# A change to a kernel

A Trainium2 kernel in Tile. Each change is traced through the code before it is run; then its result is given, and at the end why.

## The inputs

From the reference program:

~~~python
D_MODEL = 1024
BATCH = 1
SEQ = 256
DEPTH = 1
HEAD_DIM = 128
MOBA_HEADS = 6
MOBA_BLOCK = 256
MOBA_TOPK = 3
MOBA_QCHUNK = 32
GMLP_GROUPS = 6
GMLP_GROUP_DIM = 128
GMLP_CHUNK = 128
XATTN_HEADS = 4
MEM_LEN = 256
ROPE_THETA = 500000.0
ROT_DIM = HEAD_DIM // 4
EPS = 1e-6
A_WIDTH = MOBA_HEADS * HEAD_DIM
B_WIDTH = GMLP_GROUPS * GMLP_GROUP_DIM
C_WIDTH = XATTN_HEADS * HEAD_DIM
IN_SPLITS = (A_WIDTH, A_WIDTH, A_WIDTH, A_WIDTH, B_WIDTH, B_WIDTH, B_WIDTH, C_WIDTH, C_WIDTH, D_MODEL, D_MODEL, D_MODEL)
IN_WIDTH = 4 * A_WIDTH + 3 * B_WIDTH + 2 * C_WIDTH + 3 * D_MODEL
kernel_name = "hybrid_moba_gmlp_xattn_gated_layer"
_drawn_inputs = setup_inputs
def setup_inputs(seed: int = 0) -> dict:
    key = jax.random.key(seed)
    ks = jax.random.split(key, 16)
    f32 = jnp.float32
    def nrm(k, shape, fan_in):
        return jax.random.normal(k, shape, f32) * (fan_in ** -0.5)
    def gain(k, shape):
        return 1.0 + 0.1 * jax.random.normal(k, shape, f32)
    return {
        "x": jax.random.normal(ks[0], (BATCH, SEQ, D_MODEL), f32),
        "mem": jax.random.normal(ks[1], (BATCH, MEM_LEN, D_MODEL), f32),
        "norm_g": gain(ks[2], (DEPTH, D_MODEL)),
        "mem_norm_g": gain(ks[3], (DEPTH, D_MODEL)),
        "final_norm_g": gain(ks[4], (D_MODEL,)),
        "w_in": nrm(ks[5], (DEPTH, D_MODEL, IN_WIDTH), D_MODEL),
        "w_mem_kv": nrm(ks[6], (DEPTH, D_MODEL, 2 * C_WIDTH), D_MODEL),
        "gmlp_ln_g": gain(ks[7], (DEPTH, B_WIDTH)),
        "w_spatial": nrm(ks[8], (DEPTH, GMLP_GROUPS, GMLP_CHUNK, GMLP_CHUNK), GMLP_CHUNK),
        "b_spatial": gain(ks[9], (DEPTH, GMLP_GROUPS, GMLP_CHUNK)),
        "w_branch_a": nrm(ks[10], (DEPTH, A_WIDTH, D_MODEL), A_WIDTH),
        "w_branch_b": nrm(ks[11], (DEPTH, B_WIDTH, D_MODEL), B_WIDTH),
        "w_branch_c": nrm(ks[12], (DEPTH, C_WIDTH, D_MODEL), C_WIDTH),
        "w_out": nrm(ks[13], (DEPTH, D_MODEL, D_MODEL), D_MODEL),
    }
def setup_inputs(seed=0):
    import zlib
    import numpy as np
    out = dict(_drawn_inputs(seed))
    spreads = {}
    factors = {'mem_norm_g': 8.0, 'gmlp_ln_g': 2.676, 'b_spatial': 4.25}
    for name, (base, spread) in spreads.items():
        noise = np.random.default_rng([zlib.crc32(name.encode()), seed]).standard_normal(out[name].shape)
        drawn = base * np.exp(spread * noise) if base else spread * noise
        out[name] = __import__('jax').numpy.asarray(drawn.astype(out[name].dtype))
    for name, factor in factors.items():
        out[name] = (out[name] * factor).astype(out[name].dtype)
    return out
~~~

## The kernel

This version passes the check below. Parts that the changes do not touch are left out, as marked.

~~~python
from contextlib import ExitStack
import numpy as np
import concourse.bass as bass
import concourse.tile as tile
from concourse import mybir
from concourse._compat import with_exitstack
from concourse.masks import make_identity
F32 = mybir.dt.float32
F32R = mybir.dt.float32r
BF16 = mybir.dt.bfloat16
AF = mybir.ActivationFunctionType
OP = mybir.AluOpType
AX = mybir.AxisListType
PSUM = bass.MemoryType.PSUM
D = 1024
S = 256
KD = D // 128
HA, GB, HC = 6, 6, 4
AW, BW, CW = 768, 768, 512
EPS = 1e-6
SCALE = 128 ** -0.5
NEG = -3.0e38
CH = 1024
# ... lines 24 to 37 stand in the diff
PLAN = plan()
PE, DVE, ACT, POOL, QUEUE = range(5)
class Units:
    def __init__(self, start, ahead, margin):
        self.t, self.ahead, self.margin = [start] * 5, ahead, margin
        self.todo, self.end = [], {}
    def add(self, name, e, us, fn, after=(), first=False, wait=0.0, due=10 ** 6):
        self.todo.insert(0 if first else len(self.todo), (name, e, us, fn, tuple(after), wait, due))
    def chain(self, name, *parts, after=(), due=10 ** 6, first=False):
        for i, (e, us, fn) in enumerate(parts):
            n = name if i == len(parts) - 1 else f"{name}.{i}"
            self.add(n, e, us, fn, after, due=due[i] if isinstance(due, list) else due, first=first)
            after = [n]
    def run(self, e, us, ready=0.0):
        self.t[e] = max(self.t[e], ready) + us
        if e == POOL:
            self.t[DVE] += 0.4 * us
        return self.t[e]
    def ready(self, after):
        return max([self.end[a] for a in after], default=0.0) + 0.1
    def fits(self, u, i, pe, now):
        name, e, us, fn, after, wait, due = u
# ... lines 60 to 68 left out
    def slot(self, i, pe):
        now, u = self.t[PE], True
        while u:
            if pe:
                now = self.t[PE]
            u = next((u for u in self.todo if self.fits(u, i, pe, now)), None)
            if u:
                self.todo.remove(u)
                name, e, us, fn, after, wait, due = u
                at = self.ready(after)
# ... lines 79 to 85 stand in the diff
    act = ctx.enter_context(tc.tile_pool(name="act", bufs=1))
    wts = ctx.enter_context(tc.tile_pool(name="wts", bufs=1))
    work = ctx.enter_context(tc.tile_pool(name="work", bufs=2))
    psum = ctx.enter_context(tc.tile_pool(name="psum", bufs=1, space=PSUM))
    V = {}
    def slot_tile(name, shape, tag, dt=F32):
        V[name] = act.tile(shape, dt, name=name, tag=tag)
        return V[name]
    def pair(name, tag, n):
        t = slot_tile(name, [128, n, 2, S], tag, F32R)
        V[name + "h"], V[name + "l"] = t[:, :, 0, :], t[:, :, 1, :]
        return V[name + "h"], V[name + "l"]
    def bank():
        return psum.tile([128, 512], F32, name="aux", tag="aux", bufs=4)
    def acc_bank():
        return psum.tile([128, 512], F32, name="acc", tag="acc", bufs=4)
# ... lines 102 to 105 left out
    RAW, SPL, LEAD = 3, 4, 3
    raw, hi, lo = {}, {}, {}
    def raw_alloc(j):
        raw[j] = wts.tile([128, PIECE], F32, name="raw", tag="raw", bufs=RAW)
    def load_part(j, a, b):
        src = bass.AP(tensor=w.tensor, offset=w.offset + j * 128 * PIECE + a, ap=[[PIECE, 128], [1, b - a]])
        nc.sync.dma_start(raw[j][:, a:b], src)
    def load(j):
        raw_alloc(j)
        parts = 2 if 20 <= j < 31 else 1
        for i in range(parts):
            load_part(j, i * PIECE // parts, (i + 1) * PIECE // parts)
    def split_alloc(c):
        hi[c] = wts.tile([128, CH], F32R, name="hi", tag="hi", bufs=SPL)
        lo[c] = wts.tile([128, CH], F32R, name="lo", tag="lo", bufs=SPL)
# ... lines 121 to 131 left out
    def split2(src, dh, dl):
        nc.scalar.activation(dh, src, AF.Copy)
        nc.vector.tensor_tensor(dl, src, dh.bitcast(F32), OP.subtract)
    XW = S + 512
    st = [act.tile([128, NG + 4 * XW], F32, name="st0", tag="p1"), act.tile([128, 4 * XW], F32, name="st1", tag="p2")]
    gain = st[0][:, 0:NG]
    gains = const.tile([128, NG], F32, name="gains")
    def st_k(k, a, b):
        o = (NG if k < 4 else 0) + (k % 4) * XW
        return st[k // 4][:, o + a:o + b]
    def load_st(queue, k, a, b):
# ... lines 143 to 152 stand in the diff
        load_st(nc.sync, k, 0, b)
        if b < XW:
            load_st(nc.scalar, k, b, XW)
# ... lines 156 to 166 stand in the diff
    make_identity(nc, ident)
    nc.gpsimd.memset(eps, EPS)
    nc.gpsimd.tensor_copy(ones, nc.const_aps.tensor(1.0, (128, 128), F32))
    nc.scalar.preload_act_table(AF.Sqrt)
    warm = nc.const_aps.tensor(1.0, (128, 512), BF16)
# ... lines 172 to 178 stand in the diff
        return V["j" + name]
    rstd = const.tile([128, 2], F32, name="rstd")
    rstm = const.tile([128, 2], F32, name="rstm")
# ... lines 182 to 189 stand in the diff
            (DVE, 0.2, lambda: nc.vector.reciprocal(dst, rt))
    def rms_diag(r, name):
        bc["d" + name] = dg = work.tile([128, 2, 2, 128], F32R, name="dg", tag="jt", bufs=3)
        for t in range(2):
            nc.vector.tensor_scalar(dg[:, 0, t, :], ident, r[:, t:t + 1], None, op0=OP.mult)
            nc.vector.scalar_tensor_tensor(dg[:, 1, t, :], ident, r[:, t:t + 1], dg[:, 0, t, :].bitcast(F32),
                                           op0=OP.mult, op1=OP.subtract)
    def rms_bcast(name):
        bc["p" + name] = bank()
# ... lines 199 to 201 left out
    def rms_out(name):
        bc[name] = work.tile([128, S], F32, name="bc", tag="ssq", bufs=2)
        nc.scalar.activation(bc[name], bc["p" + name][:, 0:S], AF.Copy)
    def rms_all(name, r):
        return (DVE, 1.2, lambda: rms_diag(r, name)), (PE, 0.24, lambda: rms_bcast(name)), \
            (ACT, 0.4, lambda: rms_out(name))
    def gain_hi(src, g, dh):
        nc.scalar.activation(dh, src, AF.Copy, scale=g)
    def gain_lo(src, g, dh, dl):
        nc.vector.scalar_tensor_tensor(dl, src, g, dh.bitcast(F32), op0=OP.mult, op1=OP.subtract)
# ... lines 212 to 227 stand in the diff
    for name, g in PLAN:
        if name in TOK:
            chunks += [("tok", name, g * 512, 2 * i) for i in range(4)]
        else:
            chunks.append(("fea", name, g))
    n_in = len(chunks)
    for half in range(2):
        chunks += [("br", half, i) for i in range(KD)]
    n_br = len(chunks)
# ... lines 237 to 241 left out
    acc = {}
    U = Units(4.5, 2.5, 0.8)
    now = [0]
    def mm3(p, s_hi, s_lo, m_hi, m_lo, first, last):
        nc.tensor.matmul(p, s_hi, m_hi, start=first, stop=False)
        nc.tensor.matmul(p, s_hi, m_lo, start=False, stop=False)
        nc.tensor.matmul(p, s_lo, m_hi, start=False, stop=last)
    def scaled_lo(dl, p, f, dh):
        nc.vector.scalar_tensor_tensor(dl, p, f, dh.bitcast(F32), op0=OP.mult, op1=OP.subtract)
    def sub_lo(dl, p, dh):
        nc.vector.tensor_tensor(dl, p, dh.bitcast(F32), OP.subtract)
    def later(name, e, us, fn, *args, after=(), due=10 ** 6):
        U.add(name, e, us, lambda: fn(*args), after=list(after) + [f"c{now[0]}"], first=True, due=due)
# ... lines 255 to 269 stand in the diff
                                         wt[c][:, i * 512 + a:i * 512 + b], start=k + n == 0,
                                         stop=k == KD - 1 and n == len(parts) - 1)
                continue
            for t in range(2):
# ... lines 274 to 281 stand in the diff
                slot_tile(f"sigs{g}", [128, (1, 1, 3, 0, 0, 1)[g], 2, 512], ("sg0", "sg1", "p1", "", "", "p2")[g])
            sig[g] = V["sigs2"][:, g - 2] if 1 < g < 5 else V[f"sigs{g}"][:, 0]
            for t in range(2):
                nc.scalar.activation(sig[g][:, t, :], acc[name, o][t], AF.Sigmoid if g > 1 else AF.Copy)
                U.run(ACT, 0.62, U.end[f"c{c}"])
            if g < 2:
# ... lines 288 to 317 stand in the diff
        p = acc_bank()
        pa, pb = p[:, 0:S], p[:, S:2 * S]
        long = [(p, hi[c][:, hsl(k)], src[:, k].rearrange("p a s -> p (a s)")) for k in range(KD)]
        short = [(pa, lo[c][:, hsl(k)], src[:, k, 0, :]) for k in range(KD)]
        passes = long[:-1] + short + long[-1:]
        for i, (o, wt, m) in enumerate(passes):
            nc.tensor.matmul(o, wt, m, start=i == 0, stop=i == len(passes) - 1)
        def join(dst):
            nc.scalar.activation(dst, pa, AF.Copy)
            U.end[f"e{c}"] = U.run(ACT, 0.4, U.end[f"c{c}"])
            later(f"{name}{h}", DVE, 0.42, lambda: nc.vector.tensor_tensor(dst, dst, pb, OP.add), after=[f"e{c}"],
                  due=c + 1)
        if name in ("q", "k"):
            if name == "q" and h == 0:
# ... lines 332 to 354 stand in the diff
            join(V["ub"][:, h, :])
        elif name in ("ga", "gc"):
            if h == 0:
                slot_tile(name, [128, HA if name == "ga" else HC, S], name)
            join(V[name][:, h, :])
# ... lines 360 to 371 left out
    def setup_consts():
# ... lines 373 to 375 left out
        nc.gpsimd.affine_select(out=mask[:, 128:256], in_=mask[:, 128:256], pattern=[[-1, 128]], base=0,
                                channel_multiplier=1, compare_op=OP.is_ge, fill=NEG)
    def rows(a, n):
        return bass.AP(tensor=a.tensor, offset=a.offset, ap=[[0, 128], [1, n]])
    def setup_gmlp():
        nc.sync.dma_start(wsp, w_sp)
        nc.sync.dma_start(bsb.rearrange("p g t -> p (g t)"), rows(b_sp, BW))
        slot_tile("lng", [128, BW], "lng")
        nc.sync.dma_start(V["lng"], rows(ln_g, BW))
# ... lines 385 to 423 stand in the diff
    def rope_move(r, back):
        if r == 0 and not back:
            slot_tile("mid", [128, HC, 512], "xr")
        rows = V["mid"][:, HC - 1, 0:S]
        for i in range(4):
            part, own = rows[32 * i:32 * i + 32, :], V["qk"][0:32, 2 * r + i // 2, i % 2, :]
            nc.sync.dma_start(*((own, part) if back else (part, own)))
    def rope_pair(r):
        x, sh = (V["mid"][:, HC - 1, i * S:i * S + S] for i in range(2))
        nc.vector.stream_shuffle(sh, x, [(i + 16) % 32 for i in range(32)])
        nc.vector.tensor_tensor(sh, sh, trig[:, 1, :], OP.mult)
        nc.vector.tensor_tensor(x, x, trig[:, 0, :], OP.mult)
        nc.vector.tensor_tensor(x, x, sh, OP.add)
    def turn_rows(dst, src, a):
        for b in range(4):
            nc.vector.transpose(dst(slice(32 * b, 32 * b + 32), slice(32 * a, 32 * a + 32)),
                                src(slice(32 * a, 32 * a + 32), slice(32 * b, 32 * b + 32)))
    TURN = (2, 3)
    def transpose4(p, blocks):
        for j, src in enumerate(blocks):
            nc.tensor.transpose(p[:, hsl(j)], src, ident)
    ST = {}
    def softmax_max(mx):
        nm = work.tile([128, 2], F32, name="nm", tag="nm", bufs=4)
        nc.vector.tensor_scalar(nm, mx, -SCALE, None, op0=OP.mult)
        return nm
    def softmax_exp(kind, h):
        nm, srcs = ST[kind + "m", h]
        sm = work.tile([128, 2], F32, name="sm", tag="sm", bufs=4)
        p = work.tile([128, 512], F32, name="p", tag="p", bufs=3)
        off = [0, srcs[0].shape[-1], srcs[0].shape[-1] + srcs[1].shape[-1]]
        for t in range(2):
            nc.scalar.activation(p[:, off[t]:off[t + 1]], srcs[t], AF.Exp, bias=nm[:, t:t + 1], scale=SCALE,
                                 accum_out=sm[:, t:t + 1])
        ST[kind, h] = (p, sm, off)
    def softmax_sum(kind, h):
        ST[kind + "r", h] = work.tile([128, 2], F32, name="rc", tag="rc", bufs=3)
        nc.vector.reciprocal(ST[kind + "r", h], ST[kind, h][1])
    def softmax_norm(kind, h):
        p, _, off = ST[kind, h]
        for t in range(2):
            pt = p[:, off[t]:off[t + 1]]
            nc.scalar.activation(pt, pt, AF.Copy, scale=ST[kind + "r", h][:, t:t + 1])
    def a_split_hi(h):
        qk = V["qk"][:, h].rearrange("p a s -> p (a s)")[:, 128:512]
        qh, ql = (work.tile([128, 384], F32R, name=n, tag=n, bufs=2) for n in ("qh", "ql"))
        nc.scalar.activation(qh, qk, AF.Copy)
        ST["q", h] = (qk, qh, ql)
    def a_split_lo(h):
        qk, qh, ql = ST["q", h]
        sub_lo(ql, qk, qh)
    def a_scores(h):
        q = V["qk"][:, h]
        _, qh, ql = ST["q", h]
        ST["as", h] = ps = bank()
        nc.tensor.matmul(ps[:, 0:128], q[:, 0, 0:128], q[:, 1, 0:128], start=True, stop=True)
        mm3(ps[:, 128:384], qh[:, 0:128], ql[:, 0:128], qh[:, 128:384], ql[:, 128:384], True, True)
    def a_max(h):
        ps = ST["as", h]
        sc = work.tile([128, 384], F32, name="sc", tag="sc", bufs=2)
        mx = work.tile([128, 2], F32, name="mx", tag="mx", bufs=3)
        for t, (a, b) in enumerate(((0, 128), (128, 384))):
            m = mask[:, 128:256] if t == 0 else mask
            nc.vector.tensor_tensor_reduce(sc[:, a:b], ps[:, a:b], m, 1.0, NEG, OP.add, OP.max,
                                           mx[:, t:t + 1])
        ST["am", h] = (softmax_max(mx), (sc[:, 0:128], sc[:, 128:384]))
# ... lines 490 to 493 left out
    def p_lo(kind, h, n):
        ps, pth, ptl = ST[kind + "T", h]
        sub_lo(ptl[:, 0:n], ps[:, 0:n], pth[:, 0:n])
    def a_pT(h):
        p = ST["a", h][0]
        ST["ap", h] = bank()
        transpose4(ST["ap", h], [p[:, hsl(j)] for j in range(3)])
    def a_turn(h, a):
        p = ST["a", h][0][:, 0:384].rearrange("p (m s) -> p m s", m=3)
        ST["ap", h] = V["mid"][:, TURN.index(h), :]
        pt = ST["ap", h][:, 0:384].rearrange("p (m s) -> p m s", m=3)
        turn_rows(lambda r, s: pt[r, :, s], lambda r, s: p[r, :, s], a)
    def a_pT_out(h):
        ps = ST["ap", h]
        pth = p_tiles("a", h, ps)
        nc.scalar.activation(pth[:, 0:S], ps[:, 0:S], AF.Copy)
        if h in TURN:
            ST["a1", h] = ps[:, S:S + 128]
            return
        ST["a1", h] = work.tile([128, 128], F32, name="pt1", tag="pt1", bufs=2)
        nc.scalar.activation(ST["a1", h], ps[:, S:S + 128], AF.Copy)
    def a_pv(h):
        _, pth, ptl = ST["aT", h]
        v0 = V["v0"]
        ST["ao", h] = ps = bank()
        mm3(ps[:, 0:S], v0[:, 0, hsl(h)], v0[:, 1, hsl(h)], pth[:, 0:S], ptl[:, 0:S], True, False)
        nc.tensor.matmul(ps[:, 128:256], V["v1"][:, hsl(h)], ST["a1", h], start=False, stop=True)
    def a_out(h):
# ... lines 522 to 528 stand in the diff
    def ln_stats():
        for t in range(2):
            st = work.tile([128, 2, 6], F32, name="bst", tag="bst")
            for i in range(2):
                nc.vector.bn_stats(st[:, i, :], V["vb"][:, t, 384 * i:384 * (i + 1)])
            nc.vector.bn_aggr(lst[:, t, :], st)
    U.chain("lnr", (DVE, 2.4, ln_stats),
            (ACT, 0.3, lambda: nc.scalar.activation(lrt, lst[:, :, 1], AF.Sqrt, bias=eps, scale=1.0)),
# ... lines 537 to 572 stand in the diff
    def ln_gain(t):
        nc.gpsimd.tensor_tensor(V["vb"][:, t, :], V["vb"][:, t, :], V["lng"], OP.mult)
    def c_scores(h):
        cx = V["cx"]
        ST["cs", h] = ps = bank()
        for t in range(2):
            mm3(ps[:, t * S:(t + 1) * S], cx[:, 0, h, tsl(t)], V["qcl"][:, h, tsl(t)], cx[:, 1, h, :],
                V["mkl"][:, h, :], True, True)
    def c_max(h):
        ps = ST["cs", h]
        mx = work.tile([128, 2], F32, name="mx", tag="mx", bufs=3)
        nc.vector.tensor_reduce(mx, ps.rearrange("p (t k) -> p t k", t=2), axis=AX.X, op=OP.max)
        ST["cm", h] = (softmax_max(mx), (ps[:, 0:256], ps[:, 256:512]))
    def c_pT(h):
        p = ST["c", h][0]
        ST["cp", h] = bank()
# ... lines 589 to 595 stand in the diff
        ST["cp", h] = V["ct"][:, h, :]
    def c_pT_out(h):
        ps = ST["cp", h]
        nc.scalar.activation(p_tiles("c", h, ps), ps, AF.Copy)
    def c_pv(h):
        _, pth, ptl = ST["cT", h]
        mv = V["cx"][:, 2].rearrange("p (t a) b -> p t (a b)", t=2)
        ST["co", h] = ps = bank()
        for m in range(2):
            ms = slice(m * S, (m + 1) * S)
# ... lines 606 to 623 stand in the diff
              after=["exps"] + [f"{name}{i}" for i in range(n)])
    U.add("silu", None, 0, lambda: None, after=["gcs", "gas"] + [f"gbs{i}" for i in range(GB // 2)])
    for t in range(2):
        U.chain(f"lna{t}", (DVE, 1.1, lambda t=t: ln_centre(t)), (POOL, 2.0, lambda t=t: ln_gain(t)), after=["lnr", "gmlp", f"qsl{HA - 1}"])
    def mix_unit(i):
        ST["mp", i] = p = bank()
# ... lines 630 to 633 left out
                nc.tensor.matmul(pv[:, a, t, :], V["vb"][:, t, hsl(g)], wsp[:, g, :],
                                 start=True, stop=True)
# ... lines 636 to 643 left out
    def two_split(name, views, after, due=10 ** 6):
        def hi_part():
            src, dh, _ = views()
            nc.scalar.activation(dh, src, AF.Copy)
        def lo_part():
            src, dh, dl = views()
            nc.vector.tensor_tensor(dl, src, dh.bitcast(F32), OP.subtract)
        U.chain(name, (ACT, 0.6, hi_part), (DVE, 0.68, lo_part), after=after, due=due)
    def alloc(*specs):
        def fn():
            for s in specs:
# ... lines 655 to 661 stand in the diff
              after=[f"av{2 * i}", f"av{2 * i + 1}", "gas"])
        two_split(f"oaT{i}", lambda hs=hs: (V["qk"][:, hs, 0, :], V["ah"][:, hs, :], V["al"][:, hs, :]),
                  [f"ga_{i}", "oaTa"], due=sig2 - 2)
    U.add("ocTa", None, 0, alloc(("och", [128, HC, S], "och", F32R), ("ocl", [128, HC, S], "ocl", F32R)),
          after=[f"cs{h}" for h in range(HC)])
    for i in range(3):
        U.chain(f"mix{i}", (PE, 0.82, lambda i=i: mix_unit(i)), (DVE, 0.85, lambda i=i: mix_bias(i)),
                after=["lna0", "lna1", f"cp{HC - 1}"])
    for i in range(3):
        U.add(f"mg{i}", POOL, 1.6, lambda i=i: nc.gpsimd.tensor_tensor(
# ... lines 672 to 677 left out
    for i in range(3):
        hs = slice(2 * i, 2 * i + 2)
        two_split(f"obT{i}", lambda hs=hs: (V["ub"][:, hs, :], V["obh"][:, hs, :], V["obl"][:, hs, :]),
                  [f"mg{i}", "obTa"])
    for i in range(2):
        hs = slice(2 * i, 2 * i + 2)
# ... lines 684 to 687 left out
    U.add("fin", None, 0, load_fin, after=["oaT0", "oaT1", "oaT2"], wait=8.0)
    BR = [("a", k) for k in range(HA)] + [("b", k) for k in range(GB)] + [("c", k) for k in range(HC)]
    def y_units(half, i, after):
        k = slice(4 * half + 2 * i, 4 * half + 2 * i + 2)
        def turn():
# ... lines 693 to 697 left out
    def mm_br(c):
# ... lines 699 to 702 left out
        src = {"a": (V["ah"], V["al"], HA, 0), "b": (V["obh"], V["obl"], GB, 2),
               "c": (V["och"], V["ocl"], HC, 4)}
        for i in range(2):
            br, k = BR[2 * part + i]
            sh, sl, n, gi = src[br]
# ... lines 708 to 759 left out
    def out_store(t, n):
# ... lines 761 to 769 left out
        nc.scalar.activation(z[:, 512:768], z[:, 512:768], AF.Copy, scale=rf)
        nc.vector.scalar_tensor_tensor(z[:, 768:D], last, rf, V["fing"][:, 768:D], op0=OP.mult, op1=OP.mult)
        nc.sync.dma_start(out[:, t, 512:D], z[:, 512:D])
    for c in range(n_br + 4):
        now[0] = c
        if c == n_br:
            residual_parts()
        if c == n_br - 8:
            load_x()
        s = c + LEAD
# ... lines 780 to 786 stand in the diff
        U.end[f"c{c}"] = U.run(PE, 2.78 if kind == "fea" else 2.73, U.end.get(f"s{c}", 0.0))
        if kind == "tok":
            mm_tok(c)
        elif kind == "fea":
            mm_fea(c)
        elif kind == "br":
            mm_br(c)
        else:
            mm_out(c, 0)
            for a, b in (((0, 256), (256, 512)) if chunks[c][1] else ((0, 512),)):
                mm_out(c, 1, a, b)
        U.slot(c, True)
    assert not U.todo, [u[0] for u in U.todo]
# ... lines 800 to 823 left out
def kernel(x, mem, norm_g, mem_norm_g, final_norm_g, w_in, w_mem_kv, gmlp_ln_g, w_spatial, b_spatial,
# ... lines 825 to 827 left out
    def tr(a):
        return a[0].T.reshape(KD, 128, S).transpose(1, 0, 2)
    x, mem = np.asarray(x), np.asarray(mem)
# ... lines 831 to 833 left out
    for nm, n in (("qa", AW), ("ka", AW), ("va", AW), ("ga", AW), ("ub", BW), ("vb", BW), ("gb", BW),
                  ("qc", CW), ("gc", CW), ("ma", D), ("mb", D), ("mc", D)):
# ... lines 836 to 839 left out
    def fea(ms):
# ... lines 841 to 849 left out
    parts, two = [], []
    for name, g in PLAN:
        if name in TOK:
            parts.append(tok(cols[name][:, g * 512:(g + 1) * 512]))
        else:
            two.append(cols[name][:, g * 128:(g + 1) * 128])
            if len(two) == 2:
                parts.append(fea(two))
                two = []
    w = np.concatenate(parts + [br.reshape(-1), wo.reshape(-1)])
# ... lines 860 to 875 stand in the diff
        "w": w,
        "w_sp": np.ascontiguousarray(np.asarray(w_spatial)[0].transpose(2, 0, 1)),
        "b_sp": np.ascontiguousarray(np.asarray(b_spatial)[0]),
        "rope": np.ascontiguousarray(rope),
# ... lines 880 to 882 left out
    for nm, a in arrays.items():
        feed[f"in_{nm}_dram"] = a
        args.append(nc.dram_tensor(f"in_{nm}_dram", a.shape, mybir.dt.from_np(a.dtype), kind="ExternalInput").ap())
    args.append(nc.dram_tensor("out_0_dram", (128, 2, D), F32, kind="ExternalOutput").ap())
# ... lines 887 to 891 left out
~~~

## The check

Each version is built for the chip and then run in the instruction-level simulator with its race detector on. The run must end, and the outputs must be finite and agree with the reference within bounds. A version can fail by a data race, a semaphore race, a deadlock, NaN or inf, wrong values, a read of memory that it has not written, or a refusal by the build. The simulator fills memory that was never written with NaN and refuses most reads of bytes that still belong to an earlier tile. Tile gives a tile its slot at its first write; tiles of one tag take their slots in the order in which the code first writes them, while other ready work may be reordered; a deadlock over slots is found when the kernel is built.

## Change 1, to the kernel above

~~~diff
--- before.py
+++ after.py
@@ -24,14 +24,13 @@
 PIECE = 2 * CH
 NG = 2 * KD
 def plan():
-    p = [("vvb", g) for g in range(3)]
+    p = [("mv", 0)] + [("mk", h) for h in range(HC)] + [("vvb", g) for g in range(3)]
+    p += [("qc", h) for h in range(HC)]
     for r in range(3):
         p += [(n, h) for h in (2 * r, 2 * r + 1) for n in ("q", "k")]
-        p += ([("sig", 0)], [("gc", h) for h in range(HC)], [("ga", h) for h in range(4)])[r]
+        p += ([("sig", 0)], [("gc", h) for h in range(HC)], [("sig", 1)])[r]
         p += [("ub", 2 * r + i) for i in range(2)]
-    p += [(n, h) for n in ("qc", "mk") for h in range(HC)]
-    p += [("mv", 0), ("sig", 1)]
-    p += [("ga", h) for h in range(4, HA)]
+    p += [("ga", h) for h in range(HA)]
     p += [("gb", g) for g in range(GB)]
     return p + [("sig", g) for g in range(2, 6)]
 TOK = ("vvb", "mv", "sig")
@@ -79,7 +78,7 @@
                 self.end[name] = (at if e is None else self.run(e, us, at)) + wait
                 fn()
 @with_exitstack
-def tile_hybrid_layer(ctx: ExitStack, tc: tile.TileContext, xw, memT, mem, x, fin_g, ln_g, w, w_sp, b_sp, rope, out):
+def tile_hybrid_layer(ctx: ExitStack, tc: tile.TileContext, mw, xT, mem, x, fin_g, ln_g, w, w_sp, b_sp, rope, out):
     nc = tc.nc
     ctx.enter_context(tc.manual_schedule())
     const = ctx.enter_context(tc.tile_pool(name="const", bufs=1))
@@ -143,10 +142,10 @@
         o = 0 if k < 4 else -NG - 4 * XW
         row, at = (NG + XW, 0) if k == 0 else (XW, 128 * (NG + k * XW))
         a, b = (a and a + NG, b + NG) if k == 0 else (a, b)
-        src = bass.AP(tensor=xw.tensor, offset=xw.offset + at + a, ap=[[row, 128], [1, b - a]])
+        src = bass.AP(tensor=mw.tensor, offset=mw.offset + at + a, ap=[[row, 128], [1, b - a]])
         o += NG + k * XW if k else 0
         queue.dma_start(st[k // 4][:, o + a:o + b], src)
-    def x_k(k):
+    def mem_k(k):
         return st_k(k, 0, S)
     for k in range(KD):
         b = S + (256 if k == 0 else 128) if k < 2 else XW
@@ -156,11 +155,17 @@
     raw_alloc(2)
     load_part(2, 0, CH)
     load_part(2, CH, PIECE)
-    load(3)
     def load_x():
         slot_tile("xk", [128, 2, D], "xr")
         nc.sync.dma_start(V["xk"], x)
     load_x()
+    slot_tile("xt", [128, KD, S], "mr")
+    for i in range(2):
+        nc.sync.dma_start(V["xt"][:, 4 * i:4 * i + 4, :], xT[:, 4 * i:4 * i + 4, :])
+    load(3)
+    for t, g in enumerate(("och", "ocl")):
+        slot_tile(f"mm{t}", [128, D], g)
+        nc.sync.dma_start(V[f"mm{t}"], mem[:, t, :])
     ones = const.tile([128, 128], F32R, name="ones")
     eps = const.tile([128, 1], F32, name="eps")
     ident = const.tile([128, 128], F32, name="ident")
@@ -172,7 +177,7 @@
     wp = bank()
     for n in 8 * [512]:
         nc.tensor.matmul(wp[:, 0:n], warm[:, 0:128], warm[:, 0:n], start=True, stop=True)
-    hh, hl = pair("h", "x2", KD)
+    mh, ml = pair("m", "x2", KD)
     def join_pair(name, h):
         if h % 2 == 0:
             V["j" + name] = work.tile([128, 2, S], F32, name="jt", tag="jt", bufs=3)
@@ -182,8 +187,8 @@
     ssx = const.tile([128, 2], F32, name="ssx")
     ssm = const.tile([128, 2], F32, name="ssm")
     bc = {}
-    def row_squares(src, acc, junk):
-        nc.scalar.activation(junk, src, AF.Square, accum_out=acc)
+    def row_squares(src, acc):
+        nc.scalar.activation(src, src, AF.Square, accum_out=acc)
     rts = const.tile([128, 4], F32, name="rts")
     def rms_rows(acc, dst, rt):
         return (ACT, 0.35, lambda: nc.scalar.activation(rt, acc, AF.Sqrt, bias=eps, scale=1.0 / D)), \
@@ -212,16 +217,16 @@
     for c in range(4):
         split_alloc(c)
     for k in range(KD):
-        c, a, g = k // 2, (k % 2) * 512, gain[:, k:k + 1]
+        c, a, g = k // 2, (k % 2) * 512, gain[:, KD + k:KD + k + 1]
         if k in (0, 2):
-            nc.vector.tensor_scalar(hh[:, k, :], x_k(k), g, None, op0=OP.mult)
+            nc.vector.tensor_scalar(mh[:, k, :], mem_k(k), g, None, op0=OP.mult)
         elif k < 4:
-            gain_hi(x_k(k), g, hh[:, k, :])
+            gain_hi(mem_k(k), g, mh[:, k, :])
         for o, e in (((0, 256), (256, 512)) if k == 0 else ((0, 512),)):
             nc.scalar.activation(hi[c][:, a + o:a + e], st_k(k, S + o, S + e), AF.Copy)
         if k >= 4:
-            gain_hi(x_k(k), g, hh[:, k, :])
-        gain_lo(x_k(k), g, hh[:, k, :], hl[:, k, :])
+            gain_hi(mem_k(k), g, mh[:, k, :])
+        gain_lo(mem_k(k), g, mh[:, k, :], ml[:, k, :])
         nc.vector.tensor_tensor(lo[c][:, a:a + 512], st_k(k, S, XW), hi[c][:, a:a + 512].bitcast(F32), OP.subtract)
     nc.vector.tensor_copy(gains, gain)
     chunks = []
@@ -255,15 +260,14 @@
     sig = {}
     def mm_tok(c):
         _, name, o, k0 = chunks[c]
-        sh, sl = {"mv": ("mh", "ml"), "sig": ("nh", "nl")}.get(name, (None, None))
-        sh, sl = (V[sh], V[sl]) if sh else (hh, hl)
+        sh, sl = (mh, ml) if name == "mv" else (V["nh"], V["nl"])
         if k0 == 0:
-            acc[name, o] = [bank(), bank()] if o == 1024 else [acc_bank(), acc_bank()]
+            acc[name, o] = [acc_bank(), acc_bank()]
         for i in range(2):
             k = k0 + i
             if c < 4:
-                parts = (((hh, hi, 0, 256), (hh, hi, 256, 512)) if k == 0 else ((hh, hi, 0, 512),)) \
-                    + ((hl, hi, 0, 512), (hh, lo, 0, 512))
+                parts = (((mh, hi, 0, 256), (mh, hi, 256, 512)) if k == 0 else ((mh, hi, 0, 512),)) \
+                    + ((ml, hi, 0, 512), (mh, lo, 0, 512))
                 for n, (src, wt, a, b) in enumerate(parts):
                     for t in range(2):
                         nc.tensor.matmul(acc[name, o][t][:, a:b], src[:, k, tsl(t)],
@@ -274,8 +278,7 @@
                 mm3(acc[name, o][t], sh[:, k, tsl(t)], sl[:, k, tsl(t)], hi[c][:, i * 512:(i + 1) * 512],
                     lo[c][:, i * 512:(i + 1) * 512], k == 0, k == KD - 1)
         if k0 + 2 == KD and name == "vvb":
-            U.add(f"vvb.{o}", ACT, 1.6, lambda: evict_v(o), after=[f"vvb.{o - 512}" if o else "xrow", f"c{c}"],
-                  first=True)
+            evict_v(c, o)
         elif k0 + 2 == KD and name == "sig":
             g = o // 512
             if g != 3 and g != 4:
@@ -288,30 +291,35 @@
                 U.add(f"sgm{g}", ACT, 1.1, lambda: nc.scalar.activation(sig[g], sig[g], AF.Sigmoid),
                       after=["silu", f"c{n_in - 12 + 3 * g}"])
         elif k0 + 2 == KD:
-            slot_tile("mvl", [128, 2, CW], "mr0", F32R)
-            for t in range(2):
-                p, f = acc[name, o][t], rstm[:, t:t + 1]
-                h, l = V["cx"][:, 2, 2 * t:2 * t + 2, :].rearrange("p a b -> p (a b)"), V["mvl"][:, t, :]
-                nc.scalar.activation(h, p, AF.Copy, scale=f)
-                U.run(ACT, 0.62, U.end[f"c{c}"])
-                later(f"mvl{t}", DVE, 0.7, scaled_lo, l, p, f, h, due=c + 2)
-            U.end[f"{name}.{o}"] = U.end[f"c{c}"]
-    def evict_v(o):
+            U.add("mve", ACT, 1.25, evict_mv, after=["mrow", f"c{c}"], first=True)
+    def cross_tile():
+        if "cx" not in V:
+            slot_tile("cx", [128, 3, HC, S], "p2", F32R)
+    def evict_mv():
+        cross_tile()
+        slot_tile("mvl", [128, 2, CW], "ga", F32R)
+        for t in range(2):
+            p, f = acc["mv", 0][t], rstm[:, t:t + 1]
+            h, l = V["cx"][:, 2, 2 * t:2 * t + 2, :].rearrange("p a b -> p (a b)"), V["mvl"][:, t, :]
+            nc.scalar.activation(h, p, AF.Copy, scale=f)
+            later(f"mvl{t}", DVE, 0.7, scaled_lo, l, p, f, h, due=now[0] + 2)
+    def evict_v(c, o):
         if o == 0:
             slot_tile("v0", [128, 2, AW], "v0", F32R)
             slot_tile("v1", [128, AW], "v1")
             slot_tile("vb", [128, 2, BW], "vb")
         for t in range(2):
-            p, f = acc["vvb", o][t], rstd[:, t:t + 1]
+            p = acc["vvb", o][t]
             n = max(0, min(512, AW - o))
             if n and t == 0:
                 h, l = V["v0"][:, 0, o:o + n], V["v0"][:, 1, o:o + n]
-                nc.scalar.activation(h, p[:, 0:n], AF.Copy, scale=f)
-                later(f"v0l{o}", DVE, 0.65, scaled_lo, l, p[:, 0:n], f, h, due=now[0] + 2)
+                nc.scalar.activation(h, p[:, 0:n], AF.Copy)
+                later(f"v0l{o}", DVE, 0.65, sub_lo, l, p[:, 0:n], h, due=now[0] + 2)
             elif n:
-                nc.scalar.activation(V["v1"][:, o:o + n], p[:, 0:n], AF.Copy, scale=f)
+                nc.scalar.activation(V["v1"][:, o:o + n], p[:, 0:n], AF.Copy)
             if n < 512:
-                nc.scalar.activation(V["vb"][:, t, o + n - AW:o + 512 - AW], p[:, n:512], AF.Copy, scale=f)
+                nc.scalar.activation(V["vb"][:, t, o + n - AW:o + 512 - AW], p[:, n:512], AF.Copy)
+            U.end[f"vvb.{o}"] = U.run(ACT, 0.75, U.end[f"c{c}"])
     def mm_fea(c):
         _, name, h = chunks[c]
         src = V["m" if name == "mk" else "n"]
@@ -332,23 +340,23 @@
                 slot_tile("qk", [128, HA, 2, S], "p1")
             join(V["qk"][:, h, int(name == "k"), :])
         elif name in ("qc", "mk"):
-            if name == "qc" and h == 0:
-                slot_tile("cx", [128, 3, HC, S], "p2", F32R)
-                slot_tile("qcl", [128, HC, S], "och", F32R)
-            if name == "mk" and h == 0:
-                slot_tile("mkl", [128, HC, S], "ocl", F32R)
+            i, hs = int(name == "mk"), slice(h - 1, h + 1)
+            lows, tag = (("qcl", "och"), ("mkl", "ocl"))[i]
             tmp = join_pair(name, h)
             join(tmp[:, h % 2, :])
-            i, hs = int(name == "mk"), slice(h - 1, h + 1)
             if h % 2:
-                dh, dl = V["cx"][:, i, hs, :], V[("qcl", "mkl")[i]][:, hs, :]
+                def high():
+                    cross_tile()
+                    if lows not in V:
+                        slot_tile(lows, [128, HC, S], tag, F32R)
+                    nc.scalar.activation(V["cx"][:, i, hs, :], tmp, AF.Copy)
                 if i:
-                    f = bc["m"][:, None, :].to_broadcast([128, 2, S])
-                    U.add(f"mkf{h}", DVE, 0.7, lambda: nc.vector.tensor_tensor(tmp, tmp, f, OP.mult),
-                          after=[f"mk{h - 1}", f"mk{h}"], first=True)
-                U.chain(f"{name}l{h}", (ACT, 0.62, lambda: nc.scalar.activation(dh, tmp, AF.Copy)),
-                        (DVE, 0.7, lambda: sub_lo(dl, tmp, dh)), after=[f"mkf{h}"] if i else [f"qc{h - 1}", f"qc{h}"],
-                        first=True)
+                    U.add(f"mkf{h}", DVE, 0.7, lambda: nc.vector.tensor_tensor(
+                        tmp, tmp, bc["m"][:, None, :].to_broadcast([128, 2, S]), OP.mult),
+                        after=[f"mk{h - 1}", f"mk{h}", "mrms"], first=True)
+                U.chain(f"{name}l{h}", (ACT, 0.62, high),
+                        (DVE, 0.7, lambda: sub_lo(V[lows][:, hs, :], tmp, V["cx"][:, i, hs, :])),
+                        after=[f"mkf{h}"] if i else [f"qc{h - 1}", f"qc{h}"], first=True)
         elif name == "ub":
             if h == 0:
                 slot_tile("ub", [128, GB, S], "ub")
@@ -385,39 +393,32 @@
         for g in range(GB):
             nc.gpsimd.affine_select(out=wsp[:, g, :], in_=wsp[:, g, :], pattern=[[1, 128]], base=0,
                                     channel_multiplier=-1, compare_op=OP.is_ge, fill=0.0)
-    U.end["load_x"] = 18.5
-    U.add("nxa", None, 0, lambda: pair("n", "n2", KD))
+    U.end["load_x"], U.end["load_xt"], U.end["load_mem"] = 16.5, 19.0, 24.0
     for t in range(2):
-        U.add(f"xsq{t}", ACT, 1.25, lambda t=t: row_squares(V["xk"][:, t, :], ssx[:, t:t + 1], act.tile(
-            [128, D], F32, name="jx", tag=("och", "ocl")[t])), after=["load_x"], due=5)
-    U.chain("xrow", *rms_rows(ssx, rstd, rts[:, 0:2]), after=["xsq0", "xsq1"], due=5)
-    U.chain("xrms", *rms_all("x", rstd), after=["xrow"], due=[5, 6, 7])
-    for k in range(KD):
-        U.add(f"nm{k}", POOL, 1.05, lambda k=k: nc.gpsimd.tensor_tensor(x_k(k), x_k(k), bc["x"], OP.mult),
-              after=["xrms"], due=7)
-    for k in range(KD):
-        U.add(f"nxh{k}", ACT, 0.42, lambda k=k: gain_hi(x_k(k), gain[:, k:k + 1], V["nh"][:, k, :]),
-              after=[f"nm{k}", "nxa"], due=8 + k // 2)
-        U.add(f"nxl{k}", DVE, 0.5, lambda k=k: gain_lo(x_k(k), gain[:, k:k + 1], V["nh"][:, k, :], V["nl"][:, k, :]),
-              after=[f"nxh{k}"], due=8 + k // 2)
-    U.add("consts", POOL, 1.3, setup_consts, after=[f"nm{KD - 1}"], wait=4.0)
-    def load_mem():
-        for i in range(2):
-            slot_tile(f"mt{i}", [128, KD // 2, S], f"mr{i}")
-            nc.sync.dma_start(V[f"mt{i}"], memT[:, 4 * i:4 * i + 4, :])
-        for t, g in enumerate(("och", "ocl")):
-            slot_tile(f"mm{t}", [128, D], g)
-            nc.sync.dma_start(V[f"mm{t}"], mem[:, t, :])
-    def mem_alloc():
-        pair("m", "x2", KD)
-    def mem_k(k):
-        return V[f"mt{k // 4}"][:, k % 4, :]
-    U.add("load_mem", None, 0, load_mem, after=["xrms"], wait=12.0)
+        U.add(f"xsq{t}", ACT, 1.25, lambda t=t: row_squares(V["xk"][:, t, :], ssx[:, t:t + 1]),
+              after=["load_x"], due=3)
+    U.chain("xrow", *rms_rows(ssx, rstd, rts[:, 0:2]), after=["xsq0", "xsq1"], due=3)
+    U.chain("xrms", *rms_all("x", rstd)[:2], after=["xrow"], due=[3, 4])
+    def norm_k(k):
+        z = V["xt"][:, k, :]
+        nc.vector.scalar_tensor_tensor(z, z, gains[:, k:k + 1], bc["px"][:, 0:S], op0=OP.mult, op1=OP.mult)
+    def norm_hi(i):
+        if i == 0:
+            pair("n", "n2", KD)
+        nc.scalar.activation(V["nh"][:, 2 * i:2 * i + 2, :], V["xt"][:, 2 * i:2 * i + 2, :], AF.Copy)
+    def norm_lo(i):
+        ks = slice(2 * i, 2 * i + 2)
+        sub_lo(V["nl"][:, ks, :], V["xt"][:, ks, :], V["nh"][:, ks, :])
+    for i in range(KD // 2):
+        U.chain(f"nx{i}", (DVE, 0.4, lambda i=i: norm_k(2 * i)), (DVE, 0.4, lambda i=i: norm_k(2 * i + 1)),
+                (ACT, 0.62, lambda i=i: norm_hi(i)), (DVE, 0.7, lambda i=i: norm_lo(i)),
+                after=["xrms", "load_xt"], due=[5 + i // 2, 5 + i // 2, 6 + i // 2, 6 + i // 2])
     for t in range(2):
-        U.add(f"msq{t}", ACT, 1.25, lambda t=t: row_squares(V[f"mm{t}"], ssm[:, t:t + 1], V[f"mm{t}"]),
+        U.add(f"msq{t}", ACT, 1.25, lambda t=t: row_squares(V[f"mm{t}"], ssm[:, t:t + 1]),
               after=["load_mem"])
     U.chain("mrow", *rms_rows(ssm, rstm, rts[:, 2:4]), after=["msq0", "msq1"])
-    U.add("gmlp", POOL, 1.6, setup_gmlp, after=["msq0"], wait=8.0)
+    U.add("consts", POOL, 1.3, setup_consts, after=["nx3"], wait=4.0)
+    U.add("gmlp", POOL, 1.6, setup_gmlp, after=["vvb.0"], wait=8.0)
     def load_fin():
         slot_tile("fing", [128, D], "ga")
         nc.sync.dma_start(V["fing"], rows(fin_g, D))
@@ -522,7 +523,7 @@
         nc.scalar.activation(V["qk"][:, h, 0, :], ST["ao", h][:, 0:S], AF.Copy)
     def back(stage, n):
         n -= 3 if stage == "p" else 2
-        return [] if n < 0 else [f"a{stage}{n}" if n < HA else f"c{stage}{n - HA}"]
+        return [] if n < 0 else [f"c{stage}{n}" if n < HC else f"a{stage}{n - HC}"]
     lst = const.tile([128, 2, 2], F32, name="lst")
     lrs = const.tile([128, 2], F32, name="lrs")
     lrt = const.tile([128, 2], F32, name="lrt")
@@ -537,36 +538,6 @@
             (DVE, 0.2, lambda: nc.vector.reciprocal(lrs, lrt)), after=["vvb.1024"])
     U.add("sqrts", None, 0, lambda: None, after=["lnr", "mrow"])
     U.chain("mrms", *rms_all("m", rstm), after=["mrow"])
-    mk0 = chunks.index(("fea", "mk", 0))
-    def mem_units():
-        U.add("mxa", None, 0, mem_alloc, after=["vvb.1024"])
-        for k in range(KD):
-            g = gains[:, KD + k:KD + k + 1]
-            U.add(f"mxh{k}", ACT, 0.42, lambda k=k, g=g: gain_hi(mem_k(k), g, V["mh"][:, k, :]),
-                  after=["load_mem", "mxa"], due=mk0 - 5 + k // 2)
-            U.add(f"mxl{k}", DVE, 0.5, lambda k=k, g=g: gain_lo(mem_k(k), g, V["mh"][:, k, :], V["ml"][:, k, :]),
-                  after=[f"mxh{k}"], due=mk0 - 5 + k // 2)
-    for h in range(HA):
-        if h == 2:
-            mem_units()
-        if h % 2 == 0:
-            r = h // 2
-            U.add(f"rin{r}", QUEUE, 1.6, lambda r=r: rope_move(r, False), wait=1.2,
-                  after=[f"{n}{i}" for i in (h, h + 1) for n in "qk"] + ["consts"] + ([f"rout{r - 1}"] if r else []))
-            U.add(f"rp{r}", DVE, 1.65, lambda r=r: rope_pair(r), after=[f"rin{r}"])
-            U.add(f"rout{r}", QUEUE, 1.6, lambda r=r: rope_move(r, True), after=[f"rp{r}"], wait=1.2)
-        U.chain(f"qsl{h}", (ACT, 0.5, lambda h=h: a_split_hi(h)), (DVE, 0.55, lambda h=h: a_split_lo(h)),
-                after=[f"rout{h // 2}"] + ([f"as{h - 2}.0"] if h > 1 else []))
-        U.chain(f"as{h}", (PE, 0.55, lambda h=h: a_scores(h)), (DVE, 0.9, lambda h=h: a_max(h)),
-                (ACT, 1.0, lambda h=h: softmax_exp("a", h)), after=[f"qsl{h}", "sqrts"] + back("p", h))
-        U.chain(f"an{h}", (DVE, 0.2, lambda h=h: softmax_sum("a", h)), (ACT, 0.75, lambda h=h: softmax_norm("a", h)),
-                after=[f"as{h}"])
-        turn = [(DVE, 1.1, lambda h=h, a=a: a_turn(h, a)) for a in range(4)] if h in TURN else \
-            [(PE, 0.33, lambda h=h: a_pT(h))]
-        U.chain(f"ap{h}", *turn, (ACT, 0.42 if h in TURN else 0.72, lambda h=h: a_pT_out(h)),
-                after=[f"an{h}"] + back("v", h))
-        U.chain(f"av{h}", (DVE, 0.42, lambda h=h: p_lo("a", h, S)), (PE, 0.55, lambda h=h: a_pv(h)),
-                (ACT, 0.4, lambda h=h: a_out(h)), after=[f"ap{h}"])
     def ln_centre(t):
         vb = V["vb"][:, t, :]
         nc.vector.tensor_scalar(vb, vb, lst[:, t, 0:1], lrs[:, t:t + 1], op0=OP.subtract, op1=OP.mult)
@@ -589,7 +560,7 @@
         transpose4(ST["cp", h], [p[:, hsl(j)] for j in (0, 2, 1, 3)])
     def c_turn(h, a):
         if h == 0 and a == 0:
-            V["ct"] = V["mid"]
+            slot_tile("ct", [128, HC, 512], "xr")
         p = ST["c", h][0].rearrange("p (t m s) -> p m t s", t=2, m=2)
         pt = V["ct"][:, h, :].rearrange("p (m t s) -> p m t s", t=2, m=2)
         turn_rows(lambda r, s: pt[r, :, :, s], lambda r, s: p[r, :, :, s], a)
@@ -606,18 +577,37 @@
             mm3(ps[:, 0:S], mv[:, m, hsl(h)], V["mvl"][:, m, hsl(h)], pth[:, ms], ptl[:, ms], m == 0, m == 1)
     def c_out(h):
         if "oc" not in V:
-            slot_tile("oc", [128, HC, S], "mr1")
+            slot_tile("oc", [128, HC, S], "mr")
         nc.scalar.activation(V["oc"][:, h, :], ST["co", h][:, 0:S], AF.Copy)
     for h in range(HC):
         U.chain(f"cs{h}", (PE, 0.72, lambda h=h: c_scores(h)), (DVE, 0.9, lambda h=h: c_max(h)),
                 (ACT, 1.15, lambda h=h: softmax_exp("c", h)),
-                after=[f"qcl{h | 1}", f"mkl{h | 1}", "sqrts"] + back("p", HA + h), due=n_in - 26 + h)
+                after=[f"qcl{h | 1}", f"mkl{h | 1}", "sqrts"] + back("p", h))
         U.chain(f"cn{h}", (DVE, 0.2, lambda h=h: softmax_sum("c", h)), (ACT, 0.85, lambda h=h: softmax_norm("c", h)),
                 after=[f"cs{h}"])
         turn = [(DVE, 1.25, lambda h=h, a=a: c_turn(h, a)) for a in range(4)] if h < 3 else             [(PE, 0.44, lambda h=h: c_pT(h))]
-        U.chain(f"cp{h}", *turn, (ACT, 0.62, lambda h=h: c_pT_out(h)), after=[f"cn{h}"] + back("v", HA + h))
+        U.chain(f"cp{h}", *turn, (ACT, 0.62, lambda h=h: c_pT_out(h)), after=[f"cn{h}"] + back("v", h))
         U.chain(f"cv{h}", (DVE, 0.68, lambda h=h: p_lo("c", h, 512)), (PE, 0.72, lambda h=h: c_pv(h)),
                 (ACT, 0.4, lambda h=h: c_out(h)), after=[f"cp{h}", "mvl0", "mvl1"])
+    for h in range(HA):
+        if h % 2 == 0:
+            r = h // 2
+            U.add(f"rin{r}", QUEUE, 1.6, lambda r=r: rope_move(r, False), wait=1.2,
+                  after=[f"{n}{i}" for i in (h, h + 1) for n in "qk"] + ["consts"] + ([f"rout{r - 1}"] if r else []))
+            U.add(f"rp{r}", DVE, 1.65, lambda r=r: rope_pair(r), after=[f"rin{r}"])
+            U.add(f"rout{r}", QUEUE, 1.6, lambda r=r: rope_move(r, True), after=[f"rp{r}"], wait=1.2)
+        U.chain(f"qsl{h}", (ACT, 0.5, lambda h=h: a_split_hi(h)), (DVE, 0.55, lambda h=h: a_split_lo(h)),
+                after=[f"rout{h // 2}"] + ([f"as{h - 2}.0"] if h > 1 else []))
+        U.chain(f"as{h}", (PE, 0.55, lambda h=h: a_scores(h)), (DVE, 0.9, lambda h=h: a_max(h)),
+                (ACT, 1.0, lambda h=h: softmax_exp("a", h)), after=[f"qsl{h}", "sqrts"] + back("p", HC + h))
+        U.chain(f"an{h}", (DVE, 0.2, lambda h=h: softmax_sum("a", h)), (ACT, 0.75, lambda h=h: softmax_norm("a", h)),
+                after=[f"as{h}"])
+        turn = [(DVE, 1.1, lambda h=h, a=a: a_turn(h, a)) for a in range(4)] if h in TURN else \
+            [(PE, 0.33, lambda h=h: a_pT(h))]
+        U.chain(f"ap{h}", *turn, (ACT, 0.42 if h in TURN else 0.72, lambda h=h: a_pT_out(h)),
+                after=[f"an{h}"] + back("v", HC + h))
+        U.chain(f"av{h}", (DVE, 0.42, lambda h=h: p_lo("a", h, S)), (PE, 0.55, lambda h=h: a_pv(h)),
+                (ACT, 0.4, lambda h=h: a_out(h)), after=[f"ap{h}"])
     U.add("exps", None, 0, lambda: None, after=[f"as{h}" for h in range(HA)] + [f"cs{h}" for h in range(HC)])
     for name, n in (("gc", HC), ("ga", HA)):
         U.add(name + "s", ACT, n * 0.25, lambda name=name: nc.scalar.activation(V[name], V[name], AF.Silu),
@@ -655,7 +645,7 @@
                 slot_tile(*s)
         return fn
     sig2 = chunks.index(("tok", "sig", 1024, 6))
-    U.add("oaTa", None, 0, lambda: pair("a", "x2", HA), after=["mv.0"])
+    U.add("oaTa", None, 0, lambda: pair("a", "x2", HA), after=["c7"])
     for i in range(3):
         hs = slice(2 * i, 2 * i + 2)
         U.add(f"ga_{i}", POOL, 1.6, lambda hs=hs: gate_unit(V["qk"][:, hs, 0, :], V["ga"][:, hs, :]),
@@ -780,7 +770,8 @@
         U.slot(c, False)
         if s > 3:
             split(s)
-            U.end[f"s{s}"] = U.run(DVE, 1.23, U.run(ACT, 1.05, max(U.end.get(f"c{s - SPL}", 0), 9.0 + 1.45 * s)))
+            came = {2: 14.0, 3: 20.5, 4: 25.5, 5: 28.0}.get(s // 2, 0.0)
+            U.end[f"s{s}"] = U.run(DVE, 1.23, U.run(ACT, 1.05, max(U.end.get(f"c{s - SPL}", 0), came)))
         if s % 2 == 1 and 3 < s // 2 + 2 < n_pieces:
             load(s // 2 + 2)
         kind = chunks[c][0]
@@ -860,16 +851,16 @@
     gains = np.concatenate([np.asarray(norm_g)[0].reshape(KD, 128).T, np.asarray(mem_norm_g)[0].reshape(KD, 128).T],
                            axis=1)
     first = w[:2 * 128 * PIECE].reshape(2, 128, 4, 512).transpose(1, 0, 2, 3).reshape(128, KD, 512)
-    xw = np.concatenate([tr(x), first], axis=2)
-    xw = [np.concatenate([gains, xw[:, 0]], axis=1)] + [xw[:, k] for k in range(1, KD)]
+    mw = np.concatenate([tr(mem), first], axis=2)
+    mw = [np.concatenate([gains, mw[:, 0]], axis=1)] + [mw[:, k] for k in range(1, KD)]
     pos = np.arange(S, dtype=np.float32)
     inv = (np.float32(500000.0) ** (-np.arange(0, 32, 2, dtype=np.float32) / np.float32(32))).astype(np.float32)
     ang = inv[:, None] * pos[None, :]
     cs, sn = np.cos(ang).astype(np.float32), np.sin(ang).astype(np.float32)
     rope = np.tile(np.stack([np.concatenate([cs, cs]), np.concatenate([-sn, sn])], axis=1), (4, 1, 1))
     arrays = {
-        "xw": np.concatenate([a.reshape(-1) for a in xw]),
-        "memT": np.ascontiguousarray(tr(mem)),
+        "mw": np.concatenate([a.reshape(-1) for a in mw]),
+        "xT": np.ascontiguousarray(tr(x)),
         "mem": np.ascontiguousarray(mem[0].reshape(2, 128, D).transpose(1, 0, 2)),
         "x": np.ascontiguousarray(x[0].reshape(2, 128, D).transpose(1, 0, 2)),
         "fin_g": np.ascontiguousarray(final_norm_g), "ln_g": np.ascontiguousarray(np.asarray(gmlp_ln_g)[0]),
~~~

### Trace

1. Hunks in order.
- `plan()`: the order becomes mv, mk, vvb, qc, then the three q/k rounds, with all ga late.
- Arguments: `xw, memT` become `mw, xT`.
- Staging: `st0`/`st1` now carry mem. `xt` takes tag "mr", `mm0`/`mm1` take "och"/"ocl", and `xk` takes "xr".
- Pair `m` takes "x2" at the start; pair `n` takes "n2" later.
- `row_squares` squares in place. The prologue gains use columns KD+k.
- `mm_tok`: mv takes two `acc_bank()`s. `mve` waits on "mrow". vvb is evicted at once, unscaled.
- `evict_mv`: `cx` on "p2", `mvl` on "ga".
- `mm_fea`: qc and mk make `cx`/`qcl`/`mkl` lazily.
- Units: xsq, xrms, nx0..3, msq, consts and gmlp are rearranged; the `mem_units` block goes.
- `c_turn`: `ct` becomes its own tile on "xr" instead of an alias of `mid`. `oc` moves to "mr".
- Attention a is added after attention c, and `back` is reordered. `oaTa` waits on c7.
- The arrival model is `came`; the host arrays are swapped.

2. Chunk indices. mv is c0-3, mk c4-7, vvb c8-19, qc c20-23, q0/k0/q1/k1 c24-27, sig0 c28-31, ub c32-33, round 1 c34-37, gc c38-41, ub c42-43, round 2 c44-47, sig1 c48-51, ub c52-53, ga c54-59, gb c60-65, sig2-5 c66-81. So `n_in` is 82. The first four chunks are mv 0, and `c < 4` uses `mh`, `ml`, which agrees with the new staging. The host builds `first` from `w`, whose order follows `PLAN`, so the first two pieces are mv's columns.

3. Are the values right? `norm_k` writes xt·`gains[:, k]`·`bc["px"]`, that is, x with norm_g and the token factor. The vvb eviction therefore drops `scale=f`. Mem uses columns KD+k, which `gains` concatenates second; mv is scaled by `rstm` and mk by `bc["m"]`. `norm_k` has one PSUM tensor input, within the Trainium skill's limit of one for VectorE. Values agree.

4. Is destroyed data read again? `row_squares` overwrites `xk`, but `load_x()` at `c == n_br - 8` allocates and reloads it. `mm0`/`mm1` are used only for squares. `xt` becomes normalised x and is only split after that. `gain` is copied to `gains` before `qk` reuses "p1". This closes.

5. Space. "mr" holds 8·256·4 = 8192 bytes against the old two tiles of 4096. `mvl` (4096) fits under "ga" (6·256·4 = 6144). `ct` is 8192, the same as `mid`. No visible growth.

6. Is "x2" safe under `oaTa` after "c7"? c7 is mk 3, the last reader of `mh`/`ml`; mv ends at c3. This closes.

7. PSUM slots. `acc_bank` has `bufs=4`. c0 takes two for mv, mk0 (c4) takes the third, mk1 (c5) the fourth. mk2 (c6) needs a fifth. mk0's bank is freed by its `join` copy and by `later` (DVE add of `pb`, due c5); mv's banks are freed by `mve` and `mvl0/1`. Does c6 need mv's bank? Freed slots can serve whichever tile is next, so if the mk0 slot is free, c6 may take that one. mk0's add is forced at `due=c + 1`, so its slot frees by c5 and mk1's by c6. A non-rotating allocator thus gets by with two slots for the mk chain while mv holds two. A strictly rotating one would want mv's slot at c6.

8. When would `mve` be placed? `U.end["load_mem"]` is 24.0; two squares of 1.25, 0.35 and 0.2 put it near 27. In the model, c4 ends near 19.1, c5 near 24.3, and c6 starts near 24.3. So `mve` very likely falls after c6. It has no due. The vvb groups then need two banks at c8, and by then mk2/mk3 are near done. With a free pool, this question does not give a certain failure; it stays a risk.

9. "ga": `mvl` is read by `c_pv` through `cv3`; `ga` is first written at c54 by `join`. About 30 chunks, some 82 us, lie between qc and c54, so `cv3` probably precedes it, although no `after` says so.

10. "xr": three tiles follow `xk`: `ct`, `mid`, and `xk` again, in the `act` pool with `bufs=1`. Before, `V["ct"] = V["mid"]`: rope used row `HC - 1` and the turns used rows 0 to 2, so they could interleave. Now `c_turn` runs `slot_tile("ct", [128, HC, 512], "xr")`, while `rope_move` still runs `slot_tile("mid", [128, HC, 512], "xr")`. The two cannot live together. What orders all of `ct`'s uses against `mid`'s first write?

11. `rin0` has `after=` q0, q1, k0, k1 and "consts". None of `cp0..cp2` is there. `c_turn` depends on `cn{h}` only. So no edge exists in either direction.

12. Timing by hand. q0..k1 end at c27 and their joins are due one chunk later, so `rin0` is ready near c28; its engine is QUEUE, which has no other listed compute units. Cross heads: `cs0` needs `qcl1` (c21) and "sqrts", which needs "lnr" after vvb.1024 (c19); hence it starts near c22. Heads 0 to 2 each put 4·1.25 us of turns plus 0.9, 0.2 and 0.68 on DVE, about 6.8 us. Each chunk of about 2.75 us already gives DVE 1.23 us for the split, plus a 0.42 us join on a `fea` chunk. About 1.1 us is left per `fea` chunk and about 1.5 us per `tok` chunk, so three heads take over fifteen chunks, into the late 30s.

13. So at c28, head 0's `ct` is already written and heads 1, 2 still have turns to come. `rin0` issues `nc.sync.dma_start` into `mid`, whose first write waits for the release of `ct`. That release depends on `c_turn(2, 3)` and on `c_pT_out(2)`, both later in code. `rp0` on DVE follows `rin0` by 2.8 us in the model and reads `mid`; later turns sit behind it on DVE. The kernel runs under `tc.manual_schedule()`, so each engine keeps this order: DVE waits on rope, rope on the slot, the slot on DVE. The Trainium skill states that VectorE's queue is strict FIFO. The weight loads on the same `nc.sync` queue behind `rin0` stall as well.

14. The reverse order, `mid` first, also closes a cycle: `ct` would wait for the last `a_pT_out` of heads 2 and 3, whose scores wait on `back("p", HC + h)`, that is, on `cp` units for early heads (`as0` names `cp1`), and `cp0` needs `ct`. An order with all of `cp0..cp2` before `rin0` escapes. The body of `fits` is left out, so that placement is not disproved by a printed line.

15. Weighing. Arithmetic, bytes and operands look sound. The decisive change is the separate `ct` on a one-slot tag with no edge to `rope_move(0)`; the mv banks held until `mve` are a second deadlock risk, met earlier. The forecast is a slot deadlock found at the build.

Verdict before the run: it deadlocks (chance of passing: 24 in 100).

### Result

The version deadlocked.

~~~text
DeadlockException: Deadlock detected!
Tile mid_923 (needed by I-924, InstDMACopy from kernel.py::431) is waiting for a slot of tag 'xr' of pool 'act' (bufs=1); all of that tag's slots are held by ct_914.
If the tiles on a line above must be live at the same time, raise bufs= for their tag or give some of them another tag.
  line 878, in kernel: with tile.TileContext(nc) as tc:
~~~

## Trying a fix

Steps 10 and 13 found this: `ct_914` holds the only slot of 'xr' (bufs=1) when I-924, the inward DMA of `rope_move`, needs `mid_923`. The repair must give rope and turns one shared tile, whichever comes first; waiting instead would delay attention a.

~~~diff
--- before.py
+++ after.py
@@ -424,5 +424,5 @@
         nc.sync.dma_start(V["fing"], rows(fin_g, D))
     def rope_move(r, back):
-        if r == 0 and not back:
+        if "mid" not in V:
             slot_tile("mid", [128, HC, 512], "xr")
         rows = V["mid"][:, HC - 1, 0:S]
@@ -561,5 +561,7 @@
     def c_turn(h, a):
         if h == 0 and a == 0:
-            slot_tile("ct", [128, HC, 512], "xr")
+            if "mid" not in V:
+                slot_tile("mid", [128, HC, 512], "xr")
+            V["ct"] = V["mid"]
         p = ST["c", h][0].rearrange("p (t m s) -> p m t s", t=2, m=2)
         pt = V["ct"][:, h, :].rearrange("p (m t s) -> p m t s", t=2, m=2)
~~~

One tile now serves both, so no second slot is needed and no space is added. Rope keeps row 3, and cross turns rows 0 to 2. The later deadlines for "ga" and "p1", at c54 and about c69, could still hide a second slot fault, which keeps the chance below certainty. Chance of passing: 77 in 100.

The patched version passed the check.

The run confirms that sharing one tile removes the slot deadlock; the patched version was not run on a chip. The patch cures the fault without added order, and gives up `ct` as a separate tile. "The repair must give rope and turns one shared tile" is too strong: edges to `rin0` from `cv0.0`, `cv1.0` and `cv2.0` could also order the two, though no run tried them.

## Why change 1 failed

The rule comes from the code: `act` is opened with `bufs=1`, so a tile on "xr" must finish all its uses before the next is first written. Before the change, `V["ct"] = V["mid"]` made both names one tile with separate rows, so rope and the cross turns could interleave without asking for a second slot.

On a chip. The build stops while the instructions are being ordered, so no program exists and nothing reaches a chip.

The trace in hindsight. The forecast was right. Steps 10 and 13 decided it.

Step 11 is false in "depends on `cn{h}` only": `back("v", 2)` yields `cv0`, so head 2's turns wait for that too. Still, nothing there names `rin0`.

Step 14 is false in "the last `a_pT_out`": `a_pv` reads `ST["a1", h]`, a view of `mid` for heads in `TURN`. Likely too weak is "all of `cp0..cp2` before `rin0` escapes": `p_lo` likely reads `ct` in `cv0` to `cv2` as well, through a tuple built in left-out lines.

Step 13's placement rests on the unseen `fits`. The reversed order of step 14 was not run. The patch leaves the mv bank code of steps 7, 8 and 15 as it was, and the patched version passed, so that risk did not come true.

To carry over. When a change replaces an alias by a tile of its own on a one-slot tag, list every use of both tiles and look for a dependency, or a fixed order of the code, that puts all uses of one before the first write of the other; likely timing does not supply it.
